# A change to a kernel

A Trainium2 kernel in Tile. Each change is traced through the code before it is run; then its result is given, and at the end why.

## The inputs

From the reference program:

~~~python
D_MODEL = 1024
BATCH = 1
SEQ = 1024
DEPTH = 1
CHUNK = 64
EPS = 1e-6
D_MIX = D_MODEL
CONV_K = 4
SSD_HEADS = 8
SSD_HEAD_DIM = 64
SSD_DIM = SSD_HEADS * SSD_HEAD_DIM
SSD_GROUPS = 2
SSD_STATE = 128
SSD_CONV_DIM = SSD_DIM + 2 * SSD_GROUPS * SSD_STATE
ATT_HEADS = 4
ATT_KV_HEADS = 2
ATT_HEAD_DIM = 64
ATT_DIM = ATT_HEADS * ATT_HEAD_DIM
ATT_KV_DIM = ATT_KV_HEADS * ATT_HEAD_DIM
WINDOW = 128
WIN_CHUNKS = WINDOW // CHUNK
GDN_HEADS = 4
GDN_HEAD_K = 64
GDN_HEAD_V = 64
GDN_KDIM = GDN_HEADS * GDN_HEAD_K
GDN_DIM = GDN_HEADS * GDN_HEAD_V
GDN_CONV_DIM = 2 * GDN_KDIM + GDN_DIM
FF = ((8 * D_MODEL // 3 + 255) // 256) * 256
IN_SIZES = (ATT_DIM, ATT_KV_DIM, ATT_KV_DIM,
            SSD_DIM, SSD_CONV_DIM, SSD_HEADS,
            GDN_CONV_DIM, GDN_DIM, GDN_HEADS, GDN_HEADS)
IN_COLS = sum(IN_SIZES)
kernel_name = "hybrid_ssd_swa_gdn_sandwich_block"
_drawn_inputs = setup_inputs
def setup_inputs(seed: int = 0) -> dict:
    key = jax.random.key(seed)
    ks = jax.random.split(key, 24)
    L = DEPTH
    def nrm(k, shape, scale):
        return jax.random.normal(k, shape, jnp.float32) * scale
    def gain(k, shape):
        return 1.0 + 0.05 * jax.random.normal(k, shape, jnp.float32)
    def dt_bias_init(k, shape):
        u = jax.random.uniform(k, shape, jnp.float32, math.log(1e-3), math.log(1e-1))
        dtv = jnp.exp(u)
        return dtv + jnp.log(-jnp.expm1(-dtv))
    def a_log_init(k, shape):
        return jnp.log(jax.random.uniform(k, shape, jnp.float32, 1.0, 16.0))
    return {
        "x": nrm(ks[0], (BATCH, SEQ, D_MODEL), 1.0),
        "pre_mix_norm": gain(ks[1], (L, D_MODEL)),
        "post_mix_norm": gain(ks[2], (L, D_MODEL)),
        "pre_ffn_norm": gain(ks[3], (L, D_MODEL)),
        "post_ffn_norm": gain(ks[4], (L, D_MODEL)),
        "w_in": nrm(ks[5], (L, D_MODEL, IN_COLS), D_MODEL ** -0.5),
        "w_out": nrm(ks[6], (L, D_MIX, D_MODEL), D_MIX ** -0.5),
        "attn_sinks": nrm(ks[7], (L, ATT_HEADS), 0.5),
        "ssd_conv_w": nrm(ks[8], (L, CONV_K, SSD_CONV_DIM), CONV_K ** -0.5),
        "ssd_conv_b": nrm(ks[9], (L, SSD_CONV_DIM), 0.01),
        "ssd_dt_bias": dt_bias_init(ks[10], (L, SSD_HEADS)),
        "ssd_A_log": a_log_init(ks[11], (L, SSD_HEADS)),
        "ssd_D": 1.0 + 0.1 * jax.random.normal(ks[12], (L, SSD_HEADS), jnp.float32),
        "ssd_norm_w": gain(ks[13], (L, SSD_DIM)),
        "gdn_conv_w": nrm(ks[14], (L, CONV_K, GDN_CONV_DIM), CONV_K ** -0.5),
        "gdn_dt_bias": dt_bias_init(ks[15], (L, GDN_HEADS)),
        "gdn_A_log": a_log_init(ks[16], (L, GDN_HEADS)),
        "gdn_norm_w": gain(ks[17], (L, GDN_HEAD_V)),
        "ffn_w_gate": nrm(ks[18], (L, D_MODEL, FF), D_MODEL ** -0.5),
        "ffn_w_up": nrm(ks[19], (L, D_MODEL, FF), D_MODEL ** -0.5),
        "ffn_w_down": nrm(ks[20], (L, FF, D_MODEL), FF ** -0.5),
    }
def setup_inputs(seed=0):
    import zlib
    import numpy as np
    out = dict(_drawn_inputs(seed))
    spreads = {}
    factors = {'attn_sinks': 64.0,
     'ssd_conv_b': 5.464,
     'gdn_dt_bias': 34.68,
     'gdn_norm_w': 3.663,
     'gdn_A_log': 8.0}
    for name, (base, spread) in spreads.items():
        noise = np.random.default_rng([zlib.crc32(name.encode()), seed]).standard_normal(out[name].shape)
        drawn = base * np.exp(spread * noise) if base else spread * noise
        out[name] = __import__('jax').numpy.asarray(drawn.astype(out[name].dtype))
    for name, factor in factors.items():
        out[name] = (out[name] * factor).astype(out[name].dtype)
    return out
~~~

## The kernel

This version passes the check below. Parts that the changes do not touch are left out, as marked.

~~~python
import math
from contextlib import ExitStack
import numpy as np
import concourse.bass as bass
import concourse.tile as tile
from concourse import mybir
F32 = mybir.dt.float32
F32R = mybir.dt.float32r
AF = mybir.ActivationFunctionType
ALU = mybir.AluOpType
PSUM = bass.MemoryType.PSUM
DRAM = bass.MemoryType.DRAM
AX = mybir.AxisListType.X
P = 128
SEQ = 1024
D = 1024
KB = D // P
HT = 512
NT = HT // P
FF = 2816
NF = FF // P
EPS = 1e-6
NEG = -1e30
GT = 4
ACTS = 17
KQS = 2
SB = 2
WC = 544
# ... lines 29 to 40 stand in the diff
O_AQ, O_AK, O_AV, O_Z, O_X, O_DT, O_G, O_GZ, O_GB, O_GA = (
    0, 256, 384, 512, 1024, 2048, 2056, 2824, 3080, 3084)
INS = ["x", "pre_mix_norm", "post_mix_norm", "pre_ffn_norm", "post_ffn_norm", "w_in", "w_out",
       "attn_sinks", "ssd_conv_w", "ssd_conv_b", "ssd_dt_bias", "ssd_A_log", "ssd_D", "ssd_norm_w",
       "gdn_conv_w", "gdn_dt_bias", "gdn_A_log", "gdn_norm_w", "ffn_w_gate", "ffn_w_up",
# ... lines 46 to 62 left out
def trunk(ctx, tc, a):
    nc = tc.nc
    dma = nc.sync.dma_start
    act = nc.scalar.activation
    vec, pool, pe = nc.vector, nc.gpsimd, nc.tensor
    stt = vec.scalar_tensor_tensor
# ... lines 69 to 81 stand in the diff
    ps_at = ph1.enter_context(tc.tile_pool(name="ps_at", bufs=2, space=PSUM))
# ... lines 83 to 88 stand in the diff
    with tc.high_priority():
        dma(cst[:, 0:128], a["consts"][:, 0:128])
    ident, upper, ones, neg_dist = cst[:, 0:128], cst[:, 128:256], cst[:, 256:384], cst[:, 384:640]
    mhalf = perm.tile([P, 8], F32, name="mhalf")
    pool.memset(mhalf, -0.5)
# ... lines 94 to 106 left out
    def load_rest():
        dma(cst[:, 128:], a["consts"][:, 128:640])
        tmp = cpool.tile([P, HT + 3], F32, tag="cb", name="ctmp")
        dma(tmp[:, 0:140], a["consts"][:, 640:780])
        act(out=ident_r, in_=ident, func=AF.Copy)
        act(out=mask_r, in_=tmp[:, 0:128], func=AF.Copy)
        act(out=sel_r, in_=tmp[0:24, 128:140], func=AF.Copy)
# ... lines 114 to 131 left out
        for nm, b0, c0 in (("gdn", 8, 0), ("gdn", 11, 384), ("ssd", 0, 0), ("ssd", 4, 512)):
            n = 3 if nm == "gdn" else 4
            cw = cpool.tile([P, HT + 3], F32, tag="cb", name=f"cw_{nm}{c0}")
            if nm == "gdn":
                pool.memset(cw[0:5, 0:n * P], 0.0)
            dma(cw[0:4, 0:n * P], a[f"{nm}_conv_w"][0][:, c0:c0 + n * P])
            if nm == "ssd":
                dma(cw[4:5, 0:n * P], a["ssd_conv_b"][:, c0:c0 + n * P])
# ... lines 140 to 142 left out
        act(out=wconv.rearrange("p b k -> p (b k)"), in_=pt[:, 0:70], func=AF.Copy, scale=0.5)
    def bc(ap, n):
        return ap[:, :, None].to_broadcast([ap.shape[0], ap.shape[1], n])
    def rsq(v, n, stream="mm"):
        r = small.tile([P, 8], F32, tag=f"rsq_{stream}", name="rsq")
        pool.tensor_tensor(r[:, 0:n], v, mhalf[:, 0:n], op=ALU.pow)
        return r[:, 0:n]
    def split_eng():
        cnt[0] += 1
        return pool if phase[0] == 1 and cnt[0] % 2 else vec
    def split_piece(name, n, width, hi, lo, fill):
        def v(t):
            return t[:, 0:n * width].rearrange("p (k c) -> p k c", k=n)
        with tc.high_priority():
            raw = wpool.tile([P, WC], F32, tag="wr", name=f"wr_{name}")
            for dst, src in fill:
                dma(v(raw)[:, :, dst:dst + src.shape[1]], src.rearrange("(k p) c -> p k c", p=P))
            act(out=v(hi), in_=v(raw), func=AF.Copy)
# ... lines 161 to 168 stand in the diff
        for k0 in range(0, kb, n0):
            n = min(n0, kb - k0)
            nm = f"{name}{k0}"
            out += split_piece(nm, n, width, *(tiles or wpair)(nm),
                               [(dst, src[k0 * P:(k0 + n) * P]) for dst, src in srcs])
        return out
    def gemm_rows(ps, hl, wp, tsl):
        for k, ((hi, lo), (whi, wlo)) in enumerate(zip(hl, wp)):
            pe.matmul(ps, hi[:, tsl], whi, start=k == 0, stop=False)
            pe.matmul(ps, hi[:, tsl], wlo, start=False, stop=False)
            pe.matmul(ps, lo[:, tsl], whi, start=False, stop=k == len(wp) - 1)
    def gemm(ps, wp, hl):
        for k, ((whi, wlo), (hi, lo)) in enumerate(zip(wp, hl)):
            pe.matmul(ps, whi, hi, start=k == 0, stop=False)
            pe.matmul(ps, whi, lo, start=False, stop=False)
            pe.matmul(ps, wlo, hi, start=False, stop=k == len(wp) - 1)
    def split_alloc(name, hp):
        return [(hp.tile([P, HT], F32R, tag="hhi", name=f"hhi_{name}{k}", bufs=KB),
                 hp.tile([P, HT], F32R, tag="hlo", name=f"hlo_{name}{k}", bufs=KB))
                for k in range(KB)]
    def split_T(name, nats, t0, out, wcols, streams=("mm",)):
        n = len(nats)
        s = slice(t0 * P, (t0 + n) * P)
        for i, k0 in enumerate(range(0, KB, NT // n)):
# ... lines 193 to 197 left out
            for e in range(NT // n):
# ... lines 199 to 201 left out
                act(out=out[k][0][:, s], in_=q, func=AF.Copy, scale=w)
                stt(out=out[k][1][:, s], in0=q, scalar=w, in1=f32(out[k][0][:, s]),
                    op0=ALU.mult, op1=ALU.subtract)
    def cols_of(xt):
        return lambda k: xt[:, k * P:(k + 1) * P]
    def halves_of(o):
        return lambda k: o[k // 4][:, k % 4 * P:(k % 4 + 1) * P]
    def pair_of(xt):
        return [xt[:, 0:HT], xt[:, HT:D]]
    def rms_scale(t_nat):
        ss = small.tile([P, 2], F32, tag="ss", name="ss")
        for g in range(2):
            junk = jpool[0].tile([P, 512], mybir.dt.bfloat16, tag=jpool[1], name="junk", bufs=1)
            act(out=junk, in_=t_nat[:, g * 512:(g + 1) * 512], func=AF.Square,
                accum_out=ss[:, g:g + 1])
        return mean_rsq(ss, "mm")
    def mean_rsq(ss, name):
        v = small.tile([P, 1], F32, tag="ssv", name="ssv")
        vec.tensor_reduce(v, ss, axis=AX, op=ALU.add)
        vec.tensor_scalar(v, v, 1.0 / D, EPS, op0=ALU.mult, op1=ALU.add)
        return rsq(v, 1)
    w_in = a["w_in"][0]
    x_in = a["x"][0]
# ... lines 225 to 231 stand in the diff
    stp = ph1.enter_context(tc.tile_pool(name="stp", bufs=1))
    cpool = ph1.enter_context(tc.tile_pool(name="cpool", bufs=2))
    jpool[:] = [cpool, "junk"]
    carry = stp.tile([P, 14, 3], F32, name="carry")
    S_bd = stp.tile([P, 2, P], F32, name="S_bd")
# ... lines 237 to 239 left out
    def load_norm(h):
        def load(t):
            xt = npool.tile([P, D], F32, tag="nat", name=f"x_{h}{t}")
            r0 = h * HT + t * P
            dma(xt, x_in[r0:r0 + P])
            return xt
        xts = []
        with tc.high_priority():
            for t in range(NT):
                if h == 0 and t == 2:
                    break
                xts.append(load(t))
                if h == 0 and t == 0:
                    dma(nw8[:, 0:P], a["pre_mix_norm"][0].rearrange("(k p) -> k p", p=P))
        for t in range(len(xts), NT):
            xts.append(load(t))
        hT = split_alloc(f"a{h}", hpool)
# ... lines 257 to 259 left out
        for step in STEPS if h == 0 else (NT,):
            nats = []
            for xt in xts[t0:t0 + step]:
                r = rms_scale(xt)
                for g in range(2):
                    s = slice(g * HT, (g + 1) * HT)
                    vec.tensor_scalar(xt[:, s], xt[:, s], r, None, op0=ALU.mult)
                nats.append(cols_of(xt))
            split_T(f"a{h}", nats, t0, hT, 0, ("gd", "sd", "at", "mm") if h == 0 else ("mm",))
            t0 += step
        return hT
    def proj(h, hT, name, parts):
        wp = piece(f"{name}{h}", parts, KB)
        ps = ps_mm.tile([P, HT], F32, tag="mm", name=f"mm_{name}{h}")
        gemm(ps, wp, hT)
        return ps
    def proj_rows(h, hT, name, parts, width, evac):
        wp = piece(f"{name}{h}", parts, KB, width)
        for t in range(NT):
            ps = ps_mm.tile([P, HT], F32, tag="mm", name=f"mm_{name}{h}{t}")
            gemm_rows(ps[:, 0:width], hT, wp, slice(t * P, (t + 1) * P))
            evac(t, ps)
    def conv_block(h, hT, name, col, b, out):
        ps = proj(h, hT, name, [(0, w_in[:, col:col + P])])
# ... lines 284 to 288 left out
        act(out=cb[:, 3:], in_=ps, func=AF.Copy)
# ... lines 290 to 292 left out
        act(out=u, in_=ps, func=AF.Identity, scale=wconv[:, b, 3:4], bias=wconv[:, b, 4:5])
        for i in (2, 1, 0):
            stt(out=u, in0=cb[:, i:i + HT], scalar=wconv[:, b, i:i + 1], in1=u,
# ... lines 296 to 298 left out
        stt(out=out, in0=th, scalar=1.0, in1=u, op0=ALU.add, op1=ALU.mult)
    def gate_rows(h, hT, name, parts, width, more=None):
        out = [ablk(f"{name}{h}{i}") for i in range(2)]
        tiles = [out[t // 2][:, t % 2 * 256:(t % 2 + 1) * 256] for t in range(NT)]
        def evac(t, ps):
            th = cpool.tile([P, HT + 3], F32, tag="cb", name=f"gth_{name}{h}{t}")[:, 0:256]
            act(out=th, in_=ps[:, 0:256], func=AF.Tanh, scale=0.5)
            stt(out=tiles[t], in0=th, scalar=1.0, in1=ps[:, 0:256], op0=ALU.add, op1=ALU.mult)
            if more is not None:
                more(t, ps)
        proj_rows(h, hT, name, parts, width, evac)
        return tiles
    def ablk(name):
        return apool.tile([P, HT], F32, tag="act", name=name)
    def decay_block(h, hT):
        dtn = hsm.tile([P, NT, 16], F32, tag="dtn", name=f"dtn{h}", bufs=1)
        gz = gate_rows(h, hT, "gz", [(0, w_in[:, O_GZ:O_GZ + 264]), (264, w_in[:, O_DT:O_DT + 8])], 272,
                       lambda t, ps: act(out=dtn[:, t, :], in_=ps[:, 256:272], func=AF.Copy))
        def sm(name, c=12, dt=F32):
            return hsm.tile([P, NT, c], dt, tag=name, name=f"{name}{h}")
        def tmp(name):
            return hsm.tile([P, NT, 12], F32, tag=name, name=f"{name}{h}", bufs=1)
        y = tmp("y")
        vec.tensor_tensor(y, dtn[:, :, 4:16], row12[:, 0:1, :].to_broadcast([P, NT, 12]), op=ALU.add)
        beta = sm("beta", 4)
        act(out=beta, in_=dtn[:, :, 0:4], func=AF.Tanh, scale=0.5)
        vec.tensor_scalar(beta, beta, 1.0, 0.5, op0=ALU.add, op1=ALU.mult)
        ay = tmp("ay")
        stt(out=ay, in0=y, scalar=-1.0, in1=y, op0=ALU.mult, op1=ALU.max)
        e = tmp("e")
        act(out=e, in_=ay, func=AF.Exp, scale=-1.0)
        d = tmp("d")
        vec.tensor_scalar(d, e, 2.0, None, op0=ALU.add)
        vec.reciprocal(d, d)
        s = tmp("s")
        vec.tensor_tensor(s, e, d, op=ALU.mult)
        z = tmp("z")
        vec.tensor_tensor(z, s, s, op=ALU.mult)
        q = tmp("q")
        vec.tensor_scalar(q, z, 1.0 / 19.0, None, op0=ALU.mult)
        for n in (17, 15, 13, 11, 9, 7, 5, 3):
            stt(out=q, in0=q, scalar=1.0 / n, in1=z, op0=ALU.add, op1=ALU.mult)
        stt(out=q, in0=q, scalar=1.0, in1=s, op0=ALU.add, op1=ALU.mult)
        vec.tensor_scalar(y, y, 0.0, None, op0=ALU.max)
        sp = sm("sp")
        stt(out=sp, in0=q, scalar=2.0, in1=y, op0=ALU.mult, op1=ALU.add)
        da = tmp("da")
        stt(out=da, in0=sp, scalar=-1.0, in1=arow[:, None, :].to_broadcast([P, NT, 12]),
# ... lines 347 to 359 left out
        vec.tensor_tensor(dec, tot3, cs, op=ALU.subtract)
# ... lines 361 to 366 left out
        p2 = mx(f"tp_cs{h}", "gd")
# ... lines 368 to 402 left out
        vec.tensor_reduce(ssq, sq, axis=AX, op=ALU.add)
        vec.tensor_scalar(ssq, ssq, EPS, None, op0=ALU.add)
# ... lines 405 to 448 left out
    def gdn_inv(gs, vd, i):
# ... lines 450 to 461 left out
        T2 = mp([P, 8, 32], "T2")
# ... lines 463 to 468 left out
        p1 = mx(f"lx{n}", "gd")
        x1 = p1[:, 0:256].rearrange("p (h c) -> p h c", h=8)
        X = mp([P, 8, 32], "X32")
        for A in (0, 64):
            B = A + 32
# ... lines 474 to 476 left out
        p2 = mx(f"lv{n}", "gd")
# ... lines 478 to 482 left out
        for A in (64, 0):
            B = A + 32
# ... lines 485 to 487 left out
        p3 = mx(f"lX{n}", "gd")
# ... lines 489 to 492 left out
        p4 = mx(f"lV{n}", "gd")
        v3 = p4.rearrange("p (h c) -> p h c", h=8)
# ... lines 495 to 499 left out
    def gdn_scan(g, vT):
        n, t, tsl, sc, kq = g["n"], g["t"], g["tsl"], g["sc"], g["kq"]
        first = g["h"] == 0 and t == 0
# ... lines 503 to 554 left out
        vec.tensor_reduce(s4, sq, axis=AX, op=ALU.add)
        rq2 = small.tile([P, 4], F32, tag="grq2", name=f"grq2{n}")
        pool.tensor_tensor(rq2, g["rq"], g["rq"], op=ALU.mult)
        vec.tensor_tensor(s4, s4, rq2, op=ALU.mult)
# ... lines 559 to 562 left out
        vec.tensor_tensor(oo, oo, bc(cm, 64), op=ALU.mult)
        pool.tensor_tensor(oo, oo, gz, op=ALU.mult)
        dma(mixd[g["h"] * NT + t][:, 768:1024], oo.rearrange("p h d -> p (h d)"))
    def ssd_tile(h, t, g, sc, xT, BT, CT, z):
        n = f"{h}{t}{g}"
        first, last = h == 0 and t == 0, h == 1 and t == NT - 1
        tsl = slice(t * P, (t + 1) * P)
        hs, as_ = slice(4 * g, 4 * g + 4), slice(4 * g + 4, 4 * g + 8)
        def s256(tag, bufs=SB):
# ... lines 572 to 608 left out
        vec.tensor_tensor(y, yd, xd, op=ALU.add)
        vec.tensor_tensor(y, y, v4(z), op=ALU.mult)
        ss = small.tile([P, 1], F32, tag="sss", name=f"sss{n}")
# ... lines 612 to 614 left out
        vec.tensor_scalar(y, y, r, None, op0=ALU.mult)
        dma(mixd[h * NT + t][:, 256 + g * 256:512 + g * 256], y.rearrange("p h d -> p (h d)"))
    def att_tile(h, t, kv, aq, ak, av, prev):
        n = f"{h}{t}{kv}"
        first = h == 0 and t == 0
# ... lines 620 to 623 left out
        def s2(tag):
            return small.tile([P, 2], F32, tag=tag, name=f"{tag}{n}", bufs=2)
# ... lines 626 to 640 left out
        m, nm, es, sm = s2("am"), s2("anm"), s2("aes"), s2("asm")
        vec.tensor_reduce(m, sc_[:, :, k0:], axis=AX, op=ALU.max)
        stt(out=m, in0=m, scalar=0.125, in1=sinks[:, hs], op0=ALU.mult, op1=ALU.max)
# ... lines 644 to 649 left out
        vec.tensor_tensor(sm, sm, es, op=ALU.add)
        vec.reciprocal(sm, sm)
        pT = mpool.tile([P, 2, 2, P], F32, tag="apT", name=f"apT{n}")
        kts = [1] if first else [0, 1]
# ... lines 654 to 657 left out
        act(out=pT[:, kts[0]:], in_=pp[:, kts[0]:], func=AF.Copy)
# ... lines 659 to 671 left out
        dma(mixd[h * NT + t][:, kv * P:(kv + 1) * P], o.rearrange("p h d -> p (h d)"))
    att_prev = [None]
    cols = lambda c: w_in[:, c:c + P]
    def half(h, hT, order):
# ... lines 676 to 684 left out
        def values():
            vT = st["v"] = []
            for b in range(2):
                vT.append(ablk(f"gv{h}{b}"))
# ... lines 689 to 693 left out
        def ssd_blocks(g):
            blk = st[g] = {}
            for nm, b in (("B", 4 + g), ("C", 6 + g), ("x0", 2 * g), ("x1", 2 * g + 1)):
                blk[nm] = ablk(f"{nm}{h}{g}")
                conv_block(h, hT, f"{nm}{g}", O_X + b * P, b, blk[nm])
            blk["z"] = gate_rows(h, hT, f"z{g}",
                                 [(0, w_in[:, O_Z + g * 256:O_Z + (g + 1) * 256])], 256)
        def ssd(g, t):
            blk = st[g]
            ssd_tile(h, t, g, st["sc"], (blk["x0"], blk["x1"]), blk["B"], blk["C"], blk["z"][t])
        def att_blocks():
            aq = []
            for b in range(2):
                ps = proj(h, hT, f"aq{b}", [(0, w_in[:, b * 64:b * 64 + 64]),
                                            (64, w_in[:, 128 + b * 64:192 + b * 64])])
                aq.append(ablk(f"aq{h}{b}"))
                act(out=aq[b], in_=ps, func=AF.Copy)
            ps = proj(h, hT, "ak", [(0, cols(O_AK))])
            ak = ablk(f"ak{h}")
            act(out=ak, in_=ps, func=AF.Copy)
            ps = proj(h, hT, "av", [(0, cols(O_AV))])
            avT = cpool.tile([P, HT + 3], F32, tag="cb", name=f"avT{h}")[:, 0:HT]
            act(out=avT, in_=ps, func=AF.Copy)
# ... lines 717 to 720 left out
            act(out=av, in_=ps.rearrange("p (t c) -> p t c", t=NT), func=AF.Copy)
# ... lines 722 to 729 left out
        steps = dict(K=keys, V=values, G=scan, S=ssd_blocks, s=ssd, A=att_blocks, a=att, N=after)
        for step in order.split():
            steps[step[0]](*[int(c) for c in step[1:]])
        return st.get("next")
    def block(name, h, mT, hT, gw, ntile, wtiles, otile, rows, pair, streams):
        step = 2 if pair else NT
        for t0 in range(0, NT, step):
            nats = []
            for t in range(t0, t0 + step):
                mt = ntile(f"mixn{h}{t}")
                for e in range(2):
                    dma(mt[e], mixd[h * NT + t][:, e * HT:(e + 1) * HT])
                nats.append(halves_of(mt))
            split_T(f"m{h}", nats, t0, mT, 16, streams[:1])
        rows = rows()
        ng = D // gw
        o = [[] for _ in range(NT)]
        ss = [small.tile([P, ng], F32, tag=f"oss{ng}", name=f"oss{h}{t}", bufs=NT) for t in range(NT)]
        for g in range(ng):
            c0 = g * gw
            wp = piece(f"wo{h}{g}", [(0, a["w_out"][0][:, c0:c0 + gw])], KB, gw, wtiles)
            for t in range(NT):
                r0 = h * NT + t
                if g == ng - 1:
                    xt = npool.tile([P, D], F32, tag="nat", name=f"res{h}{t}")
                    dma(xt, x_in[r0 * P:(r0 + 1) * P])
                ps = ps_mm.tile([P, HT], F32, tag="mm", name=f"mm_o{h}{g}{t}")[:, 0:gw]
                gemm_rows(ps, mT, wp, slice(t * P, (t + 1) * P))
                if c0 % HT == 0:
                    o[t].append(otile(f"o{h}{g}{t}", t, c0 // HT))
                q = slice(c0 % HT, c0 % HT + gw)
                vec.tensor_tensor(o[t][-1][:, q], ps, rows[c0 // HT][:, q], op=ALU.mult)
                junk = jpool[0].tile([P, 512], mybir.dt.bfloat16, tag=jpool[1], name="junko", bufs=1)
                act(out=junk[:, 0:gw], in_=ps, func=AF.Square, accum_out=ss[t][:, g:g + 1])
                if g < ng - 1:
                    continue
                r = mean_rsq(ss[t], name)
# ... lines 767 to 773 stand in the diff
                    if e < SC:
                        act(out=o[t][e], in_=src, func=AF.Copy, scale=r)
                    else:
                        vec.tensor_scalar(o[t][e], src, r, None, op0=ALU.mult)
                if t % 2:
                    split_T(f"f{h}", [halves_of(o[t - 1]), halves_of(o[t])], t - 1, hT, 8, streams[1:])
        return hT
    def norm_rows(src, tiles):
        for g in range(2):
            dma(tiles[g], src[:, g * HT:(g + 1) * HT].to_broadcast([P, HT]))
        return tiles
    hT = load_norm(0)
    load_rest()
    hT = half(0, hT, ORD[0])
    half(1, hT, ORD[1])
    mT = split_alloc("m0", hpool)
    mT_h0 = block("o0", 0, mT, mT, 256, lambda nm: pair_of(npool.tile([P, D], F32, tag="nat", name=nm)), wpair, lambda nm, t, g: ablk(nm),
# ... lines 791 to 829 stand in the diff
        turn[0] += 1
        whi, wlo = wt
        for k, (hi, lo) in enumerate(hb[blk]):
            s = slice(k * P, (k + 1) * P)
            pe.matmul(ps, whi[:, s], hi, start=k == 0, stop=False)
            pe.matmul(ps, whi[:, s], lo, start=False, stop=False)
            pe.matmul(ps, wlo[:, s], hi, start=False, stop=k == KH - 1)
        return ps
    def keep(nm, ps):
# ... lines 839 to 992 stand in the diff
        nprod[0] += 1
# ... lines 994 to 1002 stand in the diff
            (ah, al), (bh, bl) = parts[i]
            s = slice(j * P, (j + 1) * P)
            pe.matmul(ps[j], ah[:, s], bh, start=i == 0, stop=False)
            pe.matmul(ps[j], ah[:, s], bl, start=False, stop=False)
# ... lines 1007 to 1048 stand in the diff
            act(out=dst[j], in_=ps, func=AF.Copy)
# ... lines 1050 to 1072 stand in the diff
        r = mean_rsq(sums[t], f"f{t}")
# ... lines 1074 to 1094 stand in the diff
    nc = bacc.Bacc("TRN2", target_bir_lowering=False, num_devices=1)
    arrays, args = {}, {}
    def add(name, arr):
        arr = np.ascontiguousarray(arr)
        arrays[f"in_{name}_dram"] = arr
        args[name] = nc.dram_tensor(f"in_{name}_dram", arr.shape, mybir.dt.from_np(arr.dtype),
# ... lines 1101 to 1109 left out
    args["out"] = nc.dram_tensor("out_0_dram", (1, SEQ, D), F32, kind="ExternalOutput").ap()
    with tile.TileContext(nc, schedule_with_timeline_sim=True) as tc:
        with ExitStack() as ctx:
            trunk(ctx, tc, args)
    r = run_bass_kernel_spmd(nc, [arrays], core_ids=[0])
    return r.results[0]["out_0_dram"]
~~~

## The check

Each version is built for the chip and then run in the instruction-level simulator with its race detector on. The run must end, and the outputs must be finite and agree with the reference within bounds. A version can fail by a data race, a semaphore race, a deadlock, NaN or inf, wrong values, a read of memory that it has not written, or a refusal by the build. The simulator fills memory that was never written with NaN and refuses most reads of bytes that still belong to an earlier tile. Tile gives a tile its slot at its first write; tiles of one tag take their slots in the order in which the code first writes them, while other ready work may be reordered; a deadlock over slots is found when the kernel is built.

## Change 1, to the kernel above

~~~diff
--- before.py
+++ after.py
@@ -29,12 +29,11 @@
 ORD = ("K V G0 G1 G2 G3 S0 s00 s01 s02 s03 S1 s10 s11 s12 s13 A N a0 a1 a2 a3",
        "K V G0 G1 G2 G3 S0 s00 s01 s02 s03 S1 s10 s11 s12 s13 A a0 a1 a2 a3")
 STEPS = (1, 1, 2)
-EARLY = 2
-WS = 8
+EARLY = 0
+WS = 6
 BIG = 40
 TMP = 14
 RAW = 4
-WS1 = 6
 SC = 1
 CG = P // (GT * 16)
 CW = 32 // CG
@@ -69,13 +68,13 @@
     def f32(ap):
         return ap.bitcast(F32)
     perm = ctx.enter_context(tc.tile_pool(name="perm", bufs=1))
-    wsp = [None]
     hpool = ctx.enter_context(tc.tile_pool(name="hpool", bufs=1))
     small = ctx.enter_context(tc.tile_pool(name="small", bufs=3))
     dpool = ctx.enter_context(tc.tile_pool(name="dpool", bufs=1, space=DRAM))
     ps_mm = ctx.enter_context(tc.tile_pool(name="ps_mm", bufs=2, space=PSUM))
+    wpool = ctx.enter_context(tc.tile_pool(name="wpool", bufs=3))
+    wsp = ctx.enter_context(tc.tile_pool(name="wsp", bufs=WS))
     ph1 = ExitStack()
-    wpool = ph1.enter_context(tc.tile_pool(name="wpool", bufs=3))
     npool = ph1.enter_context(tc.tile_pool(name="npool", bufs=4))
     ps_gd = ph1.enter_context(tc.tile_pool(name="ps_gd", bufs=2, space=PSUM))
     ps_sd = ph1.enter_context(tc.tile_pool(name="ps_sd", bufs=2, space=PSUM))
@@ -83,6 +82,7 @@
     banks = {"mm": ps_mm, "gd": ps_gd, "sd": ps_sd, "at": ps_at}
     jpool = [None, None]
     phase, cnt = [1], [0]
+    out_dma = nc.scalar.dma_start
     def mx(name, stream="mm"):
         return banks[stream].tile([P, 512], F32, tag=stream, name=name)
     cst = perm.tile([P, 640], F32, name="cst")
@@ -161,8 +161,7 @@
             split_eng().tensor_tensor(v(lo), v(raw), f32(v(hi)), op=ALU.subtract)
         return [(v(hi)[:, k], v(lo)[:, k]) for k in range(n)]
     def wpair(name):
-        return [wsp[0].tile([P, WC if phase[0] == 1 else 512], F32R, tag=tg, name=f"{tg}_{name}")
-                for tg in ("wh", "wl")]
+        return [wsp.tile([P, WC], F32R, tag=tg, name=f"{tg}_{name}") for tg in ("wh", "wl")]
     def piece(name, srcs, kb, width=P, tiles=None):
         out = []
         n0 = WC // width
@@ -225,7 +224,6 @@
     mixd = [dpool.tile([P, D], F32, name=f"mixd{t}") for t in range(2 * NT)]
     x1d = [dpool.tile([P, D], F32, name=f"x1d{t}") for t in range(2 * NT)]
     apool = ph1.enter_context(tc.tile_pool(name="apool", bufs=ACTS))
-    wsp[0] = ph1.enter_context(tc.tile_pool(name="wsp1", bufs=WS1))
     kqpool = ph1.enter_context(tc.tile_pool(name="kqpool", bufs=KQS))
     hsm = ph1.enter_context(tc.tile_pool(name="hsm", bufs=2))
     mpool = ph1.enter_context(tc.tile_pool(name="mpool", bufs=1))
@@ -767,7 +765,7 @@
                 for e in range(2):
                     s = slice(e * 512, (e + 1) * 512)
                     stt(out=xt[:, s], in0=o[t][e], scalar=r, in1=xt[:, s], op0=ALU.mult, op1=ALU.add)
-                dma(x1d[r0], xt)
+                out_dma(x1d[r0], xt)
                 r = rms_scale(xt)
                 for e in range(2):
                     src = xt[:, e * HT:(e + 1) * HT]
@@ -791,39 +789,35 @@
                 lambda: norm_rows(a["post_mix_norm"], [cpool.tile([P, HT + 3], F32, tag="cb", name=f"pm_row0{g}")[:, 0:HT]
                                           for g in range(2)]), False, ("mm", "sd", "at"))
     ph1.close()
+    phase[0] = 2
+    ph2t = ctx.enter_context(tc.tile_pool(name="ph2t", bufs=1, reuse_waits="tile"))
     ph2 = ctx.enter_context(tc.tile_pool(name="ph2", bufs=1, reuse_waits="tile"))
     banks["tp"] = ctx.enter_context(tc.tile_pool(name="ps_tp", bufs=2, space=PSUM, reuse_waits="tile"))
     banks["f"] = ctx.enter_context(tc.tile_pool(name="ps_f", bufs=4, space=PSUM, reuse_waits="tile"))
-    jpool[:] = [ph2, "junk"]
+    jpool[:] = [ph2t, "junk"]
     wg, wu, wd = a["ffn_w_gate"][0], a["ffn_w_up"][0], a["ffn_w_down"][0]
     out = a["out"][0]
     NP = NF // 2
     KH = KB // 2
+    add, sub, mul = ALU.add, ALU.subtract, ALU.mult
+    tt = vec.tensor_tensor
     def big(nm, dt=F32R):
         return ph2.tile([P, HT], dt, tag="big", name=nm, bufs=BIG)
     def tmp(nm):
-        return ph2.tile([P, HT], F32, tag="tmp", name=nm, bufs=TMP)
+        return ph2t.tile([P, HT], F32, tag="tmp", name=nm, bufs=TMP)
+    def raw(nm, dt=F32):
+        return ph2t.tile([P, D], dt, tag="raw", name=nm, bufs=RAW)
     def nat(nm):
-        return ph2.tile([P, D], F32, tag="nat", name=nm, bufs=2)
-    def raw(nm):
-        return ph2.tile([P, D], F32, tag="raw", name=nm, bufs=RAW)
-    def wtile(nm):
-        return [ph2.tile([P, HT], F32R, tag=tg, name=f"{tg}_{nm}", bufs=WS) for tg in ("wh", "wl")]
+        return ph2t.tile([P, D], F32, tag="nat", name=nm, bufs=2)
     def split(nm, v, tiles=None):
-        hi, lo = tiles or wtile(nm)
+        hi, lo = tiles or [t[:, 0:HT] for t in wpair(nm)]
         shape = lambda t: t.rearrange("p (k c) -> p k c", k=v.shape[1]) if len(v.shape) == 3 else t
         act(out=shape(hi), in_=v, func=AF.Copy)
-        vec.tensor_tensor(shape(lo), v, f32(shape(hi)), op=ALU.subtract)
+        tt(shape(lo), v, f32(shape(hi)), op=sub)
         return hi, lo
-    fd = [[dpool.tile([P, HT], F32, name=f"fd{f}{h}") for h in range(2)] for f in range(NF)]
+    fd = [[dpool.tile([P, HT], F32, name=f"fd{i}{n}") for n in range(7)] for i in range(NP)]
+    early_d = [[dpool.tile([P, HT], F32, name=f"es{i}{n}") for n in range(2)] for i in range(EARLY)]
     hb = {"11": mT_h0[0:KH], "21": mT_h0[KH:KB]}
-    def ffn_load(nm, w, i):
-        R = [raw(f"{nm}r{i}{e}") for e in range(2)]
-        v = [r.rearrange("p (k c) -> p k c", k=KH) for r in R]
-        with tc.high_priority():
-            for e in range(2):
-                dma(v[e], w[e * HT:(e + 1) * HT, i * 256:(i + 1) * 256].rearrange("(k p) c -> p k c", p=P))
-        return {"11": v[0][:, :, 0:P], "21": v[0][:, :, P:256], "12": v[1][:, :, 0:P], "22": v[1][:, :, P:256]}
     turn = [0]
     def prod(nm, wt, blk):
         ps = mx(nm, ("f", "tp", "f", "mm")[turn[0] % 4])
@@ -839,154 +833,171 @@
         t = tmp(nm)
         act(out=t, in_=ps, func=AF.Copy)
         return t
-    def ffn_early(nm, w, i):
+    def ffn_early(nm, w, i, e):
         n = f"{nm}{i}"
-        A = {}
+        parts = []
+        for h, b in enumerate(("11", "12")):
+            q = tmp(f"{n}q{h}").rearrange("p (k c) -> p k c", k=KH)
+            dma(q, w[h * HT:(h + 1) * HT, i * 256:i * 256 + P].rearrange("(k p) c -> p k c", p=P))
+            t = raw(f"{n}w{h}", F32R)
+            parts.append(split(f"{n}_{b}", q, (t[:, 0:HT], t[:, HT:D])))
+        s1 = keep(f"{n}s1", prod(f"{n}p1", parts[0], "11"))
+        out_dma(early_d[i][e], s1)
+        c11 = tmp(f"{n}c11")
+        tt(c11, prod(f"{n}p2", parts[1], "21"), s1, op=add)
+        return c11
+    def ffn_pair(nm, w, i, e):
+        n = f"{nm}{i}"
+        R = [raw(f"{n}r{h}") for h in range(2)]
+        v = [r.rearrange("p (k c) -> p k c", k=KH) for r in R]
+        first = i >= EARLY
+        s1 = tmp(f"{n}s1")
         with tc.high_priority():
-            for e, b in enumerate(("11", "12")):
-                A[b] = tmp(f"{n}q{e}").rearrange("p (k c) -> p k c", k=KH)
-                dma(A[b], w[e * HT:(e + 1) * HT, i * 256:i * 256 + P].rearrange("(k p) c -> p k c", p=P))
-            w1, w2 = split(f"{n}_11", A["11"]), split(f"{n}_12", A["12"])
-        s1 = keep(f"{n}s1", prod(f"{n}p1", w1, "11"))
-        c11 = tmp(f"{n}c11")
-        vec.tensor_tensor(c11, prod(f"{n}p2", w2, "21"), s1, op=ALU.add)
-        return c11, s1
-    def ffn_pair(nm, w, i, s1=None):
-        n = f"{nm}{i}"
-        A = ffn_load(nm, w, i)
-        t3 = tmp(f"{n}t3")
-        v3 = t3.rearrange("p (k c) -> p k c", k=KH)
-        first = s1 is None
-        with tc.high_priority():
-            w1 = split(f"{n}_11", A["11"]) if first else None
-            pool.tensor_tensor(v3, A["11"], A["21"], op=ALU.subtract)
-            pool.tensor_tensor(A["21"], A["21"], A["22"], op=ALU.add)
-            w5 = split(f"{n}_S1", A["21"])
+            for h in range(2):
+                dma(v[h], w[h * HT:(h + 1) * HT, i * 256:(i + 1) * 256].rearrange("(k p) c -> p k c", p=P))
+            if not first:
+                dma(s1, early_d[i][e])
+            a11, a21, a12, a22 = v[0][:, :, 0:P], v[0][:, :, P:256], v[1][:, :, 0:P], v[1][:, :, P:256]
+            v3 = tmp(f"{n}t3").rearrange("p (k c) -> p k c", k=KH)
+            w1 = split(f"{n}_11", a11) if first else None
+            tt(v3, a11, a21, op=sub)
+            tt(a21, a21, a22, op=add)
+            w5 = split(f"{n}_S1", a21)
             w7 = split(f"{n}_S3", v3)
-            pool.tensor_tensor(A["11"], A["21"], A["11"], op=ALU.subtract)
-            w6 = split(f"{n}_S2", A["11"])
-            w2 = split(f"{n}_12", A["12"]) if first else None
-            pool.tensor_tensor(A["12"], A["12"], A["11"], op=ALU.subtract)
-            w3 = split(f"{n}_S4", A["12"])
-            w4 = split(f"{n}_22", A["22"])
+            tt(a11, a21, a11, op=sub)
+            w6 = split(f"{n}_S2", a11)
+            w2 = split(f"{n}_12", a12) if first else None
+            tt(a12, a12, a11, op=sub)
+            w3 = split(f"{n}_S4", a12)
+            w4 = split(f"{n}_22", a22)
         if first:
-            s1 = keep(f"{n}s1", prod(f"{n}p1", w1, "11"))
+            act(out=s1, in_=prod(f"{n}p1", w1, "11"), func=AF.Copy)
         s5 = keep(f"{n}s5", prod(f"{n}p5", w5, "T1"))
         s7 = keep(f"{n}s7", prod(f"{n}p7", w7, "T3"))
         p6 = prod(f"{n}p6", w6, "T2")
         u = tmp(f"{n}u") if first else s1
-        vec.tensor_tensor(u, p6, s1, op=ALU.add)
-        pool.tensor_tensor(s7, s7, u, op=ALU.add)
-        pool.tensor_tensor(u, u, s5, op=ALU.add)
-        pool.tensor_tensor(s5, s7, s5, op=ALU.add)
+        tt(u, p6, s1, op=add)
+        tt(s7, s7, u, op=add)
+        tt(u, u, s5, op=add)
+        tt(s5, s7, s5, op=add)
         if first:
-            vec.tensor_tensor(s1, prod(f"{n}p2", w2, "21"), s1, op=ALU.add)
-        vec.tensor_tensor(u, prod(f"{n}p3", w3, "22"), u, op=ALU.add)
-        vec.tensor_tensor(s7, prod(f"{n}p4", w4, "T4"), s7, op=ALU.add)
+            tt(s1, prod(f"{n}p2", w2, "21"), s1, op=add)
+        tt(u, prod(f"{n}p3", w3, "22"), u, op=add)
+        tt(s7, prod(f"{n}p4", w4, "T4"), s7, op=add)
         return [s1 if first else None, u, s7, s5]
     def silu(t):
         if t is not None:
             act(out=t, in_=t, func=AF.Silu)
         return t
-    def gated(i, blk, g, u):
-        if g is not None:
-            vec.tensor_tensor(g, g, u, op=ALU.mult)
-            dma(fd[2 * i + blk // 2][blk % 2], g)
-    early = []
-    for i in range(EARLY):
-        g, sg = ffn_early("fg", wg, i)
-        silu(g)
-        u, su = ffn_early("fu", wu, i)
-        gated(i, 0, g, u)
-        early.append((sg, su))
     nats = []
     for t in range(NT):
         mt = [big(f"mixn1{t}{e}", F32) for e in range(2)]
-        for e in range(2):
-            dma(mt[e], mixd[NT + t][:, e * HT:(e + 1) * HT])
+        with tc.high_priority():
+            for e in range(2):
+                dma(mt[e], mixd[NT + t][:, e * HT:(e + 1) * HT])
         nats.append(halves_of(mt))
     mT = [(big(f"mhi{k}"), big(f"mlo{k}")) for k in range(KB)]
     for t0 in (0, 2):
         split_T("m1", nats[t0:t0 + 2], t0, mT, 16, ("tp", "mm"))
-    pm = norm_rows(a["post_mix_norm"], [ph2.tile([P, HT], F32, tag=f"row{g}", name=f"pm_row1{g}") for g in range(2)])
+    pm = norm_rows(a["post_mix_norm"], [ph2t.tile([P, HT], F32, tag=f"row{g}", name=f"pm_row1{g}") for g in range(2)])
+    GW = 256
+    ng = D // GW
     o = [[] for _ in range(NT)]
-    ss = [small.tile([P, 2], F32, tag="oss", name=f"oss1{t}", bufs=NT) for t in range(NT)]
-    for g in range(2):
-        wp = []
-        for k in range(KB):
-            r = tmp(f"wr_wo1{g}{k}")
-            with tc.high_priority():
-                dma(r, a["w_out"][0][k * P:(k + 1) * P, g * HT:(g + 1) * HT])
-                wp.append(split(f"wo1{g}{k}", r))
+    ss = [small.tile([P, ng], F32, tag=f"oss{ng}", name=f"oss1{t}", bufs=NT) for t in range(NT)]
+    for g in range(ng):
+        c0 = g * GW
+        wp = piece(f"wo1{g}", [(0, a["w_out"][0][:, c0:c0 + GW])], KB, GW)
         for t in range(NT):
-            if g == 1:
+            if g == ng - 1:
                 xt = nat(f"res1{t}")
                 dma(xt, x_in[(NT + t) * P:(NT + t + 1) * P])
-            ps = ps_mm.tile([P, HT], F32, tag="mm", name=f"mm_o1{g}{t}")
+            ps = ps_mm.tile([P, HT], F32, tag="mm", name=f"mm_o1{g}{t}")[:, 0:GW]
             gemm_rows(ps, mT, wp, slice(t * P, (t + 1) * P))
-            o[t].append(big(f"o1{g}{t}", F32))
-            vec.tensor_tensor(o[t][g], ps, pm[g], op=ALU.mult)
-            junk = ph2.tile([P, 512], mybir.dt.bfloat16, tag="junk", name="junko", bufs=1)
-            act(out=junk, in_=ps, func=AF.Square, accum_out=ss[t][:, g:g + 1])
-            if g == 0:
+            if c0 % HT == 0:
+                o[t].append(big(f"o1{g}{t}", F32))
+            q = slice(c0 % HT, c0 % HT + GW)
+            tt(o[t][-1][:, q], ps, pm[c0 // HT][:, q], op=mul)
+            junk = ph2t.tile([P, 512], mybir.dt.bfloat16, tag="junk", name="junko", bufs=1)
+            act(out=junk[:, 0:GW], in_=ps, func=AF.Square, accum_out=ss[t][:, g:g + 1])
+            if g < ng - 1:
                 continue
             r = mean_rsq(ss[t], "o1")
             for e in range(2):
                 s = slice(e * 512, (e + 1) * 512)
-                stt(out=xt[:, s], in0=o[t][e], scalar=r, in1=xt[:, s], op0=ALU.mult, op1=ALU.add)
-            dma(x1d[NT + t], xt)
+                stt(out=xt[:, s], in0=o[t][e], scalar=r, in1=xt[:, s], op0=mul, op1=add)
+            out_dma(x1d[NT + t], xt)
             r = rms_scale(xt)
             act(out=o[t][0], in_=xt[:, 0:HT], func=AF.Copy, scale=r)
-            vec.tensor_scalar(o[t][1], xt[:, HT:D], r, None, op0=ALU.mult)
+            vec.tensor_scalar(o[t][1], xt[:, HT:D], r, None, op0=mul)
     for n in ("22", "T1", "T2", "T3", "T4"):
         hb[n] = []
+    def put(n, k, v):
+        hb[n].append(split(f"{n}{k}", v, (big(f"hhi_{n}{k}"), big(f"hlo_{n}{k}"))))
+    f0, f1, t3 = [], [], []
     for k in range(KH):
-        f0 = [tmp(f"hf{e}{k}") for e in range(2)]
+        f0.append([big(f"hf{e}{k}", F32) for e in range(2)])
         for e in range(2):
             hi, lo = hb[("11", "21")[e]][k]
-            pool.tensor_tensor(f0[e], f32(hi), f32(lo), op=ALU.add)
-        f1 = []
+            tt(f0[k][e], f32(hi), f32(lo), op=add)
+    for k in range(KH):
+        f1.append([])
         for e in range(2):
             p = mx(f"tp_f{e}{k}", "tp")
             for t in range(NT):
                 pe.transpose(p[:, t * P:(t + 1) * P], o[t][e][:, k * P:(k + 1) * P], ident)
             w = ncol[:, 8 + e * KH + k:9 + e * KH + k]
-            f1.append(tmp(f"h1{e}{k}"))
-            act(out=f1[e], in_=p, func=AF.Copy, scale=w)
-        def put(n, v):
-            hb[n].append(split(f"{n}{k}", v, (big(f"hhi_{n}{k}"), big(f"hlo_{n}{k}"))))
-        put("22", f1[1])
-        t3 = tmp(f"hT3{k}")
-        vec.tensor_tensor(t3, f1[1], f1[0], op=ALU.subtract)
-        vec.tensor_tensor(f1[0], f1[0], f0[0], op=ALU.subtract)
-        put("T1", f1[0])
-        put("T3", t3)
-        vec.tensor_tensor(f1[1], f1[1], f1[0], op=ALU.subtract)
-        put("T2", f1[1])
-        pool.tensor_tensor(f0[1], f0[1], f1[1], op=ALU.subtract)
-        put("T4", f0[1])
+            f1[k].append(big(f"h1{e}{k}", F32))
+            act(out=f1[k][e], in_=p, func=AF.Copy, scale=w)
+        tt(f0[k][0], f1[k][0], f0[k][0], op=sub)
+        put("T1", k, f0[k][0])
+    for k in range(KH):
+        tt(f1[k][0], f1[k][1], f1[k][0], op=sub)
+        put("T3", k, f1[k][0])
+    for k in range(KH):
+        tt(f0[k][0], f1[k][1], f0[k][0], op=sub)
+        put("T2", k, f0[k][0])
+    for k in range(KH):
+        put("22", k, f1[k][1])
+    for k in range(KH):
+        tt(f0[k][1], f0[k][1], f0[k][0], op=sub)
+        put("T4", k, f0[k][1])
+    for i in range(EARLY):
+        g = silu(ffn_early("fg", wg, i, 0))
+        tt(g, g, ffn_early("fu", wu, i, 1), op=mul)
+        out_dma(fd[i][0], g)
     for i in range(NP):
-        sg, su = early[i] if i < EARLY else (None, None)
-        g = [silu(t) for t in ffn_pair("fg", wg, i, sg)]
-        u = ffn_pair("fu", wu, i, su)
-        for blk in range(4):
-            gated(i, blk, g[blk], u[blk])
-    pf_row = norm_rows(a["post_ffn_norm"], [ph2.tile([P, HT], F32, tag=f"row{g}", name=f"pf_row{g}") for g in range(2)])
+        g = [silu(t) for t in ffn_pair("fg", wg, i, 0)]
+        u = ffn_pair("fu", wu, i, 1)
+        if g[0] is None:
+            g[0] = u[0] = tmp(f"f11_{i}")
+            dma(g[0], fd[i][0])
+            u[0] = tmp(f"fS3_{i}")
+        else:
+            tt(g[0], g[0], u[0], op=mul)
+            out_dma(fd[i][0], g[0])
+        for blk in range(1, 4):
+            tt(g[blk], g[blk], u[blk], op=mul)
+        x11, x21, x12, x22 = g
+        out_dma(fd[i][1], x12)
+        out_dma(fd[i][2], x22)
+        tt(u[1], x21, x22, op=add)
+        out_dma(fd[i][3], u[1])
+        tt(u[0], x11, x21, op=sub)
+        out_dma(fd[i][5], u[0])
+        tt(u[2], u[1], x11, op=sub)
+        out_dma(fd[i][4], u[2])
+        tt(u[3], x12, u[2], op=sub)
+        out_dma(fd[i][6], u[3])
+    pf_row = norm_rows(a["post_ffn_norm"], [ph2t.tile([P, HT], F32, tag=f"row{g}", name=f"pf_row{g}") for g in range(2)])
     F2 = range(NP)
-    def ftile(tok, fh, i, dst):
-        dma(dst, fd[fh * NP + i][tok])
-        return dst
-    def wtil(fh, g, i, dst):
-        r0 = (fh * NP + i) * P
+    def wtil(e, g, i, dst):
+        r0 = (2 * i + e) * P
         dma(dst, wd[r0:r0 + P, g * HT:(g + 1) * HT])
         return dst
     def xtile(nm, i):
-        return hpool.tile([P, HT], F32, tag=("hhi", "hlo")[i >= KB], name=f"{nm}{i}", bufs=KB)
-    def rawt(nm, i):
-        return raw(f"{nm}{i}")[:, 0:HT]
-    X1 = X2 = Y1 = Y2 = None
+        return hpool.tile([P, HT], F32, tag=("hhi", "hlo")[i % 2], name=f"{nm}{i}", bufs=KB)
     nprod = [0]
-    def down(nm, pair, evict):
+    def down(nm, n, wfun, evict):
         ps = [mx(f"mm_{nm}{j}", "f") if nprod[0] % 2 == 0 else mx(f"mm_{nm}{j}", ("mm", "tp")[j % 2])
               for j in range(NT)]
         last = nprod[0] == 6
@@ -994,9 +1005,11 @@
         parts = []
         for i in F2:
             with tc.high_priority():
-                va, vb = pair(i)
-                parts.append((split(f"{nm}A{i}", va), split(f"{nm}B{i}", vb)))
-        cut = NP - 4 if last else NP
+                va = xtile(f"{nm}x", i)
+                dma(va, fd[i][n])
+                pa = split(f"{nm}A{i}", va)
+                parts.append((pa, split(f"{nm}B{i}", wfun(i))))
+        cut = NP - 3 if last else NP
         order = [(i, j) for i in range(cut) for j in range(NT)]
         order += [(i, j) for j in range(NT) for i in range(cut, NP)]
         for i, j in order:
@@ -1007,42 +1020,33 @@
             pe.matmul(ps[j], al[:, s], bh, start=False, stop=i == NP - 1)
             if i == NP - 1:
                 evict(j, ps[j])
-    X1, X2, Y1, Y2 = [None] * NP, [None] * NP, [None] * NP, [None] * NP
+    Y1, Y2 = [None] * NP, [None] * NP
     s1, s7, s5, u2 = [[None] * NT for _ in range(4)]
-    def p1(i):
-        X1[i] = ftile(0, 0, i, xtile("xa", i))
+    def rawt(nm, i):
+        return raw(f"{nm}{i}")[:, 0:HT]
+    def w1(i):
         Y1[i] = wtil(0, 0, i, big(f"ya{i}", F32))
-        return X1[i], Y1[i]
-    def p7(i):
-        X2[i] = ftile(1, 0, i, big(f"xb{i}", F32))
+        return Y1[i]
+    def w7(i):
         Y2[i] = wtil(0, 1, i, big(f"yb{i}", F32))
         w = wtil(1, 1, i, rawt("w22a", i))
-        ta = tmp(f"dS3{i}")
-        pool.tensor_tensor(ta, X1[i], X2[i], op=ALU.subtract)
-        vec.tensor_tensor(w, w, Y2[i], op=ALU.subtract)
-        return ta, w
-    def p5(i):
-        w = ftile(1, 1, i, rawt("f22a", i))
-        pool.tensor_tensor(X2[i], X2[i], w, op=ALU.add)
-        vec.tensor_tensor(Y2[i], Y2[i], Y1[i], op=ALU.subtract)
-        return X2[i], Y2[i]
-    def p6(i):
+        tt(w, w, Y2[i], op=sub)
+        return w
+    def w5(i):
+        tt(Y2[i], Y2[i], Y1[i], op=sub)
+        return Y2[i]
+    def w6(i):
         w = wtil(1, 1, i, rawt("w22b", i))
-        pool.tensor_tensor(X2[i], X2[i], X1[i], op=ALU.subtract)
-        vec.tensor_tensor(Y2[i], w, Y2[i], op=ALU.subtract)
-        return X2[i], Y2[i]
-    def p2(i):
-        X1[i] = ftile(0, 1, i, xtile("xc", i))
+        tt(Y2[i], w, Y2[i], op=sub)
+        return Y2[i]
+    def w2(i):
         Y1[i] = wtil(1, 0, i, big(f"yc{i}", F32))
-        return X1[i], Y1[i]
-    def p4(i):
-        w = ftile(1, 1, i, rawt("f22b", i))
-        vec.tensor_tensor(Y2[i], Y1[i], Y2[i], op=ALU.subtract)
-        return w, Y2[i]
-    def p3(i):
-        w = wtil(1, 1, i, rawt("w22c", i))
-        pool.tensor_tensor(X1[i], X1[i], X2[i], op=ALU.subtract)
-        return X1[i], w
+        return Y1[i]
+    def w4(i):
+        tt(Y2[i], Y1[i], Y2[i], op=sub)
+        return Y2[i]
+    def w3(i):
+        return wtil(1, 1, i, rawt("w22c", i))
     def copy_to(dst, alloc, nm):
         def evict(j, ps):
             dst[j] = alloc(f"{nm}{j}")
@@ -1050,23 +1054,22 @@
         return evict
     def e6(j, ps):
         u2[j] = tmp(f"du{j}")
-        vec.tensor_tensor(u2[j], ps, s1[j], op=ALU.add)
-        pool.tensor_tensor(s7[j], s7[j], u2[j], op=ALU.add)
-        pool.tensor_tensor(u2[j], u2[j], s5[j], op=ALU.add)
-        vec.tensor_tensor(s5[j], s7[j], s5[j], op=ALU.add)
-    def add_to(dst, then=None):
+        tt(u2[j], ps, s1[j], op=add)
+        tt(s7[j], s7[j], u2[j], op=add)
+        tt(u2[j], u2[j], s5[j], op=add)
+        tt(s5[j], s7[j], s5[j], op=add)
+    def add_to(dst, then):
         def evict(j, ps):
-            vec.tensor_tensor(dst[j], ps, dst[j], op=ALU.add)
-            if then:
-                then(j)
+            tt(dst[j], ps, dst[j], op=add)
+            then(j)
         return evict
     sums = {}
     def square(t, g, v):
         if t not in sums:
             sums[t] = small.tile([P, 2], F32, tag="fss", name=f"fss{t}", bufs=2 * NT)
-        junk = ph2.tile([P, 512], mybir.dt.bfloat16, tag="junk", name="junkf", bufs=1)
+        junk = ph2t.tile([P, 512], mybir.dt.bfloat16, tag="junk", name="junkf", bufs=1)
         act(out=junk, in_=v, func=AF.Square, accum_out=sums[t][:, g:g + 1])
-        vec.tensor_tensor(v, v, pf_row[g], op=ALU.mult)
+        tt(v, v, pf_row[g], op=mul)
     def finish(t, parts):
         xt = nat(f"resf{t}")
         dma(xt, x1d[t])
@@ -1074,21 +1077,21 @@
         rows = out[t * P:(t + 1) * P]
         for g in range(2):
             s = slice(g * 512, (g + 1) * 512)
-            stt(out=xt[:, s], in0=parts[g], scalar=r, in1=xt[:, s], op0=ALU.mult, op1=ALU.add)
+            stt(out=xt[:, s], in0=parts[g], scalar=r, in1=xt[:, s], op0=mul, op1=add)
         for c in [slice(0, D)] if t != NT - 1 else [slice(0, HT), slice(HT, D)]:
             dma(rows[:, c], xt[:, c])
     def last_of(t, g, v, parts):
         square(t, g, v)
         finish(t, parts)
-    down("p1", p1, copy_to(s1, lambda nm: hpool.tile([P, HT], F32, tag="hlo", name=nm, bufs=KB), "ds1"))
-    down("p7", p7, copy_to(s7, lambda nm: big(nm, F32), "ds7"))
-    down("p5", p5, copy_to(s5, tmp, "ds5"))
-    down("p6", p6, e6)
+    down("p1", 0, w1, copy_to(s1, tmp, "ds1"))
+    down("p7", 5, w7, copy_to(s7, lambda nm: big(nm, F32), "ds7"))
+    down("p5", 3, w5, copy_to(s5, lambda nm: big(nm, F32), "ds5"))
+    down("p6", 4, w6, e6)
     for j in range(NT):
         square(NT + j, 1, s5[j])
-    down("p2", p2, add_to(s1, lambda j: square(j, 0, s1[j])))
-    down("p4", p4, add_to(s7, lambda j: last_of(NT + j, 0, s7[j], (s7[j], s5[j]))))
-    down("p3", p3, add_to(u2, lambda j: last_of(j, 1, u2[j], (s1[j], u2[j]))))
+    down("p2", 1, w2, add_to(s1, lambda j: square(j, 0, s1[j])))
+    down("p4", 2, w4, add_to(s7, lambda j: last_of(NT + j, 0, s7[j], (s7[j], s5[j]))))
+    down("p3", 6, w3, add_to(u2, lambda j: last_of(j, 1, u2[j], (s1[j], u2[j]))))
 def kernel(**inputs):
     import concourse.bacc as bacc
     from concourse.bass_utils import run_bass_kernel_spmd
~~~

### Trace

1. Inventory, in diff order.
   - Constants: `EARLY` 2→0, `WS` 8→6, `WS1` goes.
   - Pools: `wpool` and `wsp` (tags `wh`, `wl`) move out of `ph1` and live for the whole kernel.
   - `out_dma` on the scalar queue is new, and stores to `x1d` move to it.
   - `wpair` always allocates `[P, WC]`.
   - Phase 2: `ph2t` holds `tmp`, `raw`, `nat`, `row*`, `junk`; `ph2` holds only `big` (40 slots).
   - DRAM: `fd` becomes 11×7 tiles and `early_d` is empty.
   - FFN: `ffn_pair` moves its adds to the vector engine and splits into `wsp`.
   - The w_out projection uses `piece` at width 256.
   - Transforms: `f0`, `f1` and the differences move from `tmp` to `big`, with `put` per k.
   - The combined activations go to `fd[i][0..6]`; `down` loads them through `xtile` in `hpool`.

2. Space in phase 2, in bytes per partition.
   - Before: `big` 81920, `tmp` 28672, `nat` 8192, `raw` 16384, `wh`/`wl` 8·2·2048 = 32768, rows 4096, junk 1024, `hpool` 32768. That is 205824.
   - After: the `wh`/`wl` term becomes 6·2·2176 = 26112, and `wpool` adds 3·2176 = 6528. That is 205696.
   - `perm` and `small` do not grow on the printed lines (tag `oss` goes, `oss4` is shared). The sum is 128 bytes lower, so space raises no new refusal. Phase 1 holds the same pools as before.

3. Does the combination algebra still match? `ffn_pair` returns `[s1, u, s7, s5]`, unpacked as `x11, x21, x12, x22`. Under the old addressing `fd[2 * i + blk // 2][blk % 2]`, block 1 is token half 1 of feature half 0, which agrees. The stored values are 0=x11, 1=x12, 2=x22, 3=x21+x22, 4=(3)−x11, 5=x11−x21, 6=x12−(4). `down` reads 0,5,3,4,1,2,6 for p1,p7,p5,p6,p2,p4,p3, the same operands the old closures formed. The feature pairing changes to rows 2i and 2i+1, and `r0 = (2 * i + e) * P` changes with it. No wrong value here.

4. `wsp` with six slots.
   - A `ffn_pair` writes seven pairs: w1, w5, w7, w6, w2, w3, w4. The seventh waits for w1's slot, freed by `prod(f"{n}p1", w1, "11")`. That product needs w1, `hb["11"]` and a bank, not w4, so it can go first.
   - `piece` at width 256 gives 544//256 = 2 k-blocks per tile, so four pairs per g; four of six.
   - The last `down` has `cut = NP - 3` = 8; rows 8, 9, 10 hold 3·2 = 6 pairs at once. Six fit.

5. `early` code with `EARLY = 0`: `first = i >= EARLY` is true for every i, so `dma(s1, early_d[i][e])` never executes. `s1` is first written by the activation copy of p1. No unwritten read arises.

6. `big` slots, first trips, 40 available. `mixn1` takes 8, `mhi`/`mlo` 16, `o1` 8, `f0` 8: total 40. The 8 mixn slots and the 16 mhi/mlo slots are released after `split_T` and the `gemm_rows` loop. The k loop then adds two `f1` and two T1 tiles four times, 16 in all, within the 24 released. The `o1` tiles go after the transposes. Live: f0 8, f1 8, T1 8 = 24.

7. T3 adds 8 (32 live), after which the four `f1[k][0]` die (28). T2 adds 8: 36 live, made of f0 8, `f1[k][1]` 4 and T1/T3/T2 24.

8. Does `put("22", k, f1[k][1])` fit? For k=0: 38, then `f1[0][1]` is released, 37. For k=1: 39→38. For k=2: 40→39. For k=3, the high part makes 40 and the low part needs slot 41. The T4 lines `tt(f0[k][1], f0[k][1], f0[k][0], op=sub)` are not first writes and have their operands ready, so the scheduler may run them early and release the four `f0[k][0]`. This place can therefore be passed.

9. The last group, T4. With "22" complete and `f0[k][0]` released, live tiles are T1, T3, T2, "22" (32) and `f0[0..3][1]` (4): 36.
   - k=0: hi and lo make 38; `f0[0][1]` dies, 37.
   - k=1: 39→38.
   - k=2: 40→39.
   - k=3: hi makes 40. The line `tt(shape(lo), v, f32(shape(hi)), op=sub)` must first write lo, the 41st tile, while `v` is `f0[3][1]`, a `big` tile whose last reader is that very instruction.

10. Can anything else release a slot? The five names hold 5·4·2 = 40 tiles, all from `big` by `(big(f"hhi_{n}{k}"), big(f"hlo_{n}{k}"))`, so 39 of them plus `f0[3][1]` fill the pool.
    - Each factor is read by all 22 `ffn_pair` calls, so T1's last reader is the p5 of the last `fu`.
    - Running ahead to it is blocked: the first call's `w4` is read only by p4, which needs T4 with k=3; p4 cannot finish, its `wsp` pair is never released, and it also holds back that call's `s7`. With six `wsp` slots, later calls' weight tiles and the `tmp` results they need do not all get through, and T1 is never released.
    - A tile is released only after all its accessors, so the subtraction cannot inherit its own input's slot.
    - The earlier code kept these inputs in `tmp`, where 40 `big` slots were exactly enough. The count is one short on every order.

11. Remaining places. `xtile` alternates `hhi` and `hlo`: six and five per `down`, within eight each; the first ones wait for the FFN's last reads of `hb["11"]` and `hb["21"]`. Vector adds with one PSUM input and one SBUF input are legal. In `down`, `Y1`, `Y2`, `ds7` and `ds5` total at most 11+11+11+8 = 41 if both Y1 generations overlap, but the first generation dies after w5, before `yc`.

12. Weighing: algebra, space and weight slots close. The `big` pool needs 41 simultaneous tiles at T4 k=3, independent of schedule. The wait cycle is lo needing a slot, the slot needing `f0[3][1]` released, and that release needing lo. The forecast is a deadlock over slots, found while building.

Verdict before the run: it deadlocks (chance of passing: 4 in 100).

### Result

The version deadlocked.

~~~text
DeadlockException: Deadlock detected!
Tile resf6_12609 (needed by I-12610, InstDMACopy from kernel.py::1075) is waiting for a slot of tag 'nat' of pool 'ph2t' (bufs=2); all of that tag's slots are held by resf4_12575, resf5_12592.
Tile hlo_T43_7530 (needed by I-7532, InstTensorTensor from kernel.py::816) is waiting for a slot of tag 'big' of pool 'ph2' (bufs=40); all of that tag's slots are held by hf13_7378, hhi_220_7497, hhi_221_7501, hhi_222_7505, hhi_223_7509, hhi_T10_7396, hhi_T11_7415, hhi_T12_7434, hhi_T13_7453, hhi_T20_7478, hhi_T21_7483, hhi_T22_7488, hhi_T23_7493, hhi_T30_7458, hhi_T31_7463, hhi_T32_7468, hhi_T33_7473, hhi_T40_7514, hhi_T41_7519, hhi_T42_7524, hhi_T43_7529, hlo_220_7498, hlo_221_7502, hlo_222_7506, hlo_223_7510, hlo_T10_7397, hlo_T11_7416, hlo_T12_7435, hlo_T13_7454, hlo_T20_7479, hlo_T21_7484 [cut]
Tile p1x0_10874 (needed by I-10875, InstDMACopy from kernel.py::1009) is waiting for a slot of tag 'hhi' of pool 'hpool' (bufs=8); all of that tag's slots are held by hhi_m00_5710, hhi_m01_5712, hhi_m02_5714, hhi_m03_5716, hhi_m04_5718, hhi_m05_5720, hhi_m06_5722, hhi_m07_5724.
Tile p1x1_10886 (needed by I-10887, InstDMACopy from kernel.py::1009) is waiting for a slot of tag 'hlo' of pool 'hpool' (bufs=8); all of that tag's slots are held by hlo_m00_5711, hlo_m01_5713, hlo_m02_5715, hlo_m03_5717, hlo_m04_5719, hlo_m05_5721, hlo_m06_5723, hlo_m07_5725.
Tile fu2t3_8290 (needed by I-8295, InstTensorTensor from kernel.py::863) is waiting for a slot of tag 'tmp' of pool 'ph2t' (bufs=14); all of that tag's slots are held by fg0s1_7535, fg0s7_7613, fg1s1_7838, fg1s7_7916, fg2s1_8141, fg2s5_8204, fg2s7_8219, fg2u_8234, fu0s5_7744, fu0s7_7759, fu0u_7774, fu1s5_8047, fu1s7_8062, fu1u_8077.
Tile fu3r0_8588 (needed by I-8591, InstDMACopy from kernel.py::857) is waiting for a slot of tag 'raw' of pool 'ph2t' (bufs=4); all of that tag's slots are held by fg3r0_8442, fg3r1_8443, fu2r0_8285, fu2r1_8286.
[cut]
~~~

## Trying a fix

Step 9 found it: `hlo_T43_7530`, first written by I-7532 at line 816, wants a 41st `big` slot of 40 while `hf13_7378`, which I-7532 reads, holds one. A repair must keep `f0[k][1]`, the T4 source, outside `big`; `tmp` is unused until the FFN.

~~~diff
--- before.py
+++ after.py
@@ -936,5 +936,5 @@
     f0, f1, t3 = [], [], []
     for k in range(KH):
-        f0.append([big(f"hf{e}{k}", F32) for e in range(2)])
+        f0.append([big(f"hf0{k}", F32), tmp(f"hf1{k}")])
         for e in range(2):
             hi, lo = hb[("11", "21")[e]][k]
~~~

After the "22" group `big` holds 32 factor tiles and four `f0[k][0]`. Each T4 subtraction releases one of those four before its `put` adds two, so the counts run 37, 38, 39, 40. The "22" group peaks at 37. Four `tmp` slots stay taken until T4 finishes, leaving ten, and T4 needs no further `tmp` tile. No pool grows. The remaining risk is a fault behind this one, in `down` or in a race that the build never reached. Chance of passing: 80 in 100.

The patched version passed the check.

The run confirms that the build no longer deadlocks and that the check passes; the patched version was not run on a chip. The patch cures the fault. It gives up the change's move to `big` for `f0[k][1]`, and the FFN has those `tmp` slots only as T4 frees them. "A repair must keep `f0[k][1]`" is too strong: by the count, moving `f0[3][1]` alone would supply the missing slot.

## Why change 1 failed

The deciding rule comes from the code and the message: a slot comes back only when every instruction that uses its tile is done, so an instruction cannot first write a tile into the slot of its own input. The factors alone fill `big`, and all stay live for every `ffn_pair`. In the first kernel `f0`, `f1` and `t3` came from `tmp`, which left every `big` slot to the factors.

On a chip. The build stops while the instructions are being ordered, so no program exists and nothing reaches a chip.

The trace in hindsight. Steps 9 and 10 decided it, and their count holds when recounted. Step 10 argued without a run that running ahead could not free a T1 tile; the result settles this, with `fu2t3` stuck on `tmp` and `fu3r0` stuck on `raw`. Step 8's supposition that the T4 subtractions release `f0[k][0]` early is borne out: `hlo_223` holds a slot, which by that step's count it could get only after an `f0[k][0]` was released, and the printed part of the list names only `hf13` among the `hf` tiles. The patched version passed with the algebra of step 3, which the failing version never ran. No second fault showed.

To carry over. When temporaries move into a pool that long-lived results already fill, count the live tiles at the last result, including the input that its own low-part instruction still reads. If none of the live tiles can be released before that last write, one slot short deadlocks whatever the order.
